# Two-layer transformer trunk with latent, window, differential and forget-gated attention

A Trainium2 kernel in Tile, and a series of changes to it. Each change is traced through the code, then its result is given.

The kernel runs two transformer layers over 1024 tokens held as two chunks of 512 columns, with features on the partitions. Matrix operands are split into a rounded `hi` and a remainder `lo`, and `kstep` sums three products per 128-row step in PSUM. Layer 0 starts with five latent projections inside `run` and then the rest of `first` through `project`; attention items then run through `pipe`, and `weave` interleaves them with further projections. Score blocks go into `S` tiles, `soft` turns them into probabilities `P`, `turn` transposes these, and `pv64` or `pv128` accumulate into an `o` tile. Every SBUF or PSUM tile takes one of its tag's slots at its first write and returns it after its last access; the framework derives all semaphores from the order in which the code writes and reads each tile.

## The inputs

The reference program's inputs, by name, type and shape:

~~~text
x: float32 [1, 1024, 1024]
c: float32 [1, 1024]
w_ada: float32 [2, 1024, 3072]
b_ada: float32 [2, 3072]
g_pre: float32 [2, 1024]
g_post: float32 [2, 1024]
ev_w_in: float32 [1, 1024, 2464]
ev_q_norm: float32 [1, 384]
ev_kv_norm: float32 [1, 256]
ev_w_uq: float32 [1, 384, 768]
ev_w_ukv: float32 [1, 256, 1024]
ev_sinks: float32 [1, 8]
ev_w_out: float32 [1, 1024, 1024]
od_w_in: float32 [1, 1024, 4104]
od_forget_bias: float32 [1, 8]
od_lambda: float32 [1, 4, 64]
od_subln: float32 [1, 128]
od_w_out: float32 [1, 1024, 1024]
~~~

## The kernel

This version passes the check below. Parts that the changes do not touch are left out, as marked.

~~~python
import math
from contextlib import ExitStack
import numpy as np
import concourse.bass as bass
import concourse.tile as tile
from concourse import mybir
from concourse._compat import with_exitstack
F32 = mybir.dt.float32
F32R = mybir.dt.float32r
I32 = mybir.dt.int32
BF16 = mybir.dt.bfloat16
AF = mybir.ActivationFunctionType
ALU = mybir.AluOpType
PSUM = bass.MemoryType.PSUM
DRAM = bass.MemoryType.DRAM
NEG = -1.0e30
BIG = 3.0e38
EPS = 1e-6
C = 512
LAM_INIT = 0.8 - 0.6 * math.exp(-0.3 * 1)
SC64 = 64 ** -0.5
SC96 = 96 ** -0.5
class Trunk:
    BUFS = dict(h=32, wr=2, wh=2, wl=2, ad=2, wx=6, qk=20, v=2, p=5, pt_h=2, pt_l=2, g=4, t=8, x8=2, sm=24)
    def __init__(self, ctx, tc, I, out):
        self.tc, self.nc, self.I, self.out = tc, tc.nc, I, out
        self.ctx = ctx
        self.sb = ctx.enter_context(tc.tile_pool(name="sb", bufs=1))
        self.ps = ctx.enter_context(tc.tile_pool(name="ps", bufs=1, space=PSUM))
        self.dr = ctx.enter_context(tc.tile_pool(name="dr", bufs=1, space=DRAM))
        self.sb2 = None
        self.BUFS = dict(self.BUFS)
        self.n = 0
        d = lambda name, shape: self.dr.tile(shape, F32, name=name, tag=name)
        self.x1d = d("x1d", [2, 128, 8, C])
        self.ogd = d("ogd", [2, 8, 2, 128, C])
        self.gd = d("gd", [8, 2, 128, C])
        self.qd = d("qd", [4, 128, 1024])
        self.qrd = d("qrd", [2, 128, 1024])
        self.kd = d("kd", [4, 128, 1024])
        self.krd = d("krd", [32, 1024])
        self.vd = d("vd", [5, 2, 128, C])
        self.wd = d("wd", [5, 2, 128, C])
        self.fd = d("fd", [8, 1024])
    EARLY = ("h", "wr", "wh", "wl", "t", "x8", "sm", "qk", "g")
    PE = mybir.EngineType.PE
    def t(self, tag, shape, dt=F32, bufs=None, pool=None):
        self.n += 1
        pool = pool or (self.sb if tag in self.EARLY else self.sb2)
        return pool.tile(shape, dt, name=f"{tag}_{self.n}", tag=tag, bufs=bufs or self.BUFS[tag])
    def tmp(self):
        return self.t("t", [128, C])
    def hl(self, tag):
        return self.t(tag, [128, C], F32R), self.t(tag, [128, C], F32R)
    def const(self, name, shape, dt=F32):
        return self.sb.tile(shape, dt, name=name, tag=name, bufs=1)
    PS = dict(S=2, pt=1, pj=2, o=1)
    def psum(self, tag):
        self.n += 1
        return self.ps.tile([128, 1024 if tag == "S" else C], F32, name=f"{tag}_{self.n}", tag=tag, bufs=self.PS[tag])
    def small(self, n=1):
        return self.t("sm", [128, 4])[:, :n]
    def split(self, hi, lo, src, lo_eng=None):
        nc = self.nc
        nc.scalar.activation(hi, src, AF.Copy)
        (lo_eng or nc.vector).tensor_tensor(out=lo, in0=src, in1=hi.bitcast(F32), op=ALU.subtract)
    def weight(self, ap, nk, m=128, pool=None):
        nc = self.nc
        tags = ("wh", "wl") if pool is None else ("wx", "wx")
        hi, lo = (self.t(g, [128, 8, 128], F32R, pool=pool) for g in tags)
        raw = self.t("wr", [128, 8, 128])[:, :nk, :m]
        nc.sync.dma_start(raw, ap)
        self.split(hi[:, :nk, :m], lo[:, :nk, :m], raw, nc.gpsimd)
        return hi, lo
    def bank(self, dense):
        if not dense:
            return self.psum("pj")
        self.turn_of = (self.turn_of + 1) % 3
        if self.turn_of == 0:
            self.pair = self.psum("S")
        return self.psum("pj") if self.turn_of == 2 else self.pair[:, self.turn_of * C:self.turn_of * C + C]
    turn_of = 2
    def kstep(self, p, w, k, h, first, last):
        nc = self.nc
        nc.tensor.matmul(p, w[0][:, k, :p.shape[0]], h[0], start=first, stop=False)
        nc.tensor.matmul(p, w[0][:, k, :p.shape[0]], h[1], start=False, stop=False)
        nc.tensor.matmul(p, w[1][:, k, :p.shape[0]], h[0], start=False, stop=last)
    def project(self, jobs, dense=False, mark=None, load=None):
        jobs = list(jobs)
        load = load or (lambda j: self.weight(j[0], j[1], j[2]))
        nxt = load(jobs[0])
        late = []
        for n, (_, _, m, parts, *_) in enumerate(jobs):
            w = nxt
            if n + 1 < len(jobs):
                nxt = load(jobs[n + 1])
            for k0, nk, src, use in parts:
                for ch in src:
                    cols = src[ch][0][0].shape[-1]
                    p = self.bank(dense)[:m, :cols]
                    for kc in range(nk):
                        self.kstep(p, w, k0 + kc, src[ch][kc], kc == 0, kc == nk - 1)
                        yield 0.65 * cols / C
                        if kc == 1 and late:
                            late.pop(0)()
                    f = use(ch, p)
                    if f:
                        late.append(f)
            if mark and mark(n):
                yield ("mark", mark(n))
        for f in late:
            f()
# ... lines 113 to 122 left out
    def rstd(self, s, n):
        nc = self.nc
        nb = s.shape[-1] // 128
        p = self.psum("pt")
        for b in range(nb):
            nc.tensor.matmul(p[:, b:b + 1], s[:, b * 128:b * 128 + 128], self.ones, start=True, stop=True)
        v, w, y = (self.small(nb) for _ in range(3))
        nc.vector.tensor_scalar(v, p[:, :nb], 1.0 / n, EPS, op0=ALU.mult, op1=ALU.add)
# ... lines 131 to 157 left out
    def setup2(self):
# ... lines 159 to 187 left out
        nc.sync.dma_start(self.rs, I["rs"])
    def ada(self, l, w, tiles, a, raw, quick=False, direct=8):
        nc = self.nc
        n = 128 * len(tiles)
        a = a[:, :n]
        rest = []
        for kc in range(8):
            r = raw()[:, :n]
            nc.sync.dma_start(r, w(kc))
            if kc >= direct:
                rest.append(r)
            elif kc and (quick or quick is None and kc % 2):
                nc.vector.scalar_tensor_tensor(out=a, in0=r, scalar=self.sc[:, kc:kc + 1], in1=a,
                                               op0=ALU.mult, op1=ALU.add)
            else:
                nc.scalar.activation(r if kc else a, r, AF.Copy, scale=self.sc[:, kc:kc + 1])
                if kc:
                    nc.gpsimd.tensor_tensor(out=a, in0=a, in1=r, op=ALU.add)
            yield 1.0
        with self.tc.high_priority(offset=60 if quick else 0):
            self.mod_tiles(l, tiles, a, rest, direct)
    def mod_tiles(self, l, tiles, a, rest, direct):
        nc = self.nc
        p = self.psum("pt")
        for j in range(len(tiles)):
            parts = [(r, self.sc[:, direct + i:direct + i + 1]) for i, r in enumerate(rest)] + [(a, self.ones)]
            for i, (r, f) in enumerate(parts):
                nc.tensor.matmul(p[:, j:j + 1], r[:, j * 128:j * 128 + 128], f, start=(i == 0), stop=(i == len(parts) - 1))
        runs = []
        for j, t in enumerate(tiles):
            if runs and t == runs[-1][1] + runs[-1][2] and t % 8:
                runs[-1][2] += 1
            else:
                runs.append([j, t, 1])
        for j, t, n in runs:
            m = self.mod[l][:, t:t + n]
            nc.vector.tensor_tensor(out=m, in0=p[:, j:j + n], in1=self.v_bada[:, l * 24 + t:l * 24 + t + n], op=ALU.add)
            if t // 8 == 1:
                nc.vector.scalar_tensor_tensor(out=m, in0=m, scalar=1.0, in1=self.v_gpre[:, l * 8 + t - 8:l * 8 + t - 8 + n],
                                               op0=ALU.add, op1=ALU.mult)
            elif t // 8 == 2:
                g = self.v_gpost[:, l * 8 + t - 16:l * 8 + t - 16 + n]
                nc.vector.scalar_tensor_tensor(out=m, in0=m, scalar=0.5, in1=g, op0=ALU.mult, op1=ALU.mult)
    def ada_behind(self):
        slot = lambda: self.t("ad", [128, C])
        for n in range(8):
            l, lo = ((0, 16), (1, 0), (1, 8), (1, 16))[n // 2]
            lo += 4 * (n % 2)
            yield from self.ada(l, lambda kc: self.I["wadab"][n, kc], range(lo, lo + 4), slot(), slot, True)
    def pre_norm(self, l, kc, x, r):
        nc = self.nc
        b, a = self.mod[l][:, kc:kc + 1], self.mod[l][:, 8 + kc:9 + kc]
        nc.vector.scalar_tensor_tensor(out=x, in0=x, scalar=a, in1=r, op0=ALU.mult, op1=ALU.mult)
        hi, lo = self.hl("h")
        if kc % 2:
            nc.scalar.activation(x, x, AF.Identity, bias=b)
            self.split(hi, lo, x, nc.gpsimd)
        else:
            nc.scalar.activation(hi, x, AF.Identity, bias=b)
            nc.vector.scalar_tensor_tensor(out=lo, in0=x, scalar=b, in1=hi.bitcast(F32),
                                           op0=ALU.add, op1=ALU.subtract)
        return hi, lo
    def rope(self, p, ch):
        nc = self.nc
        cs = slice(ch * C, ch * C + C)
        z, s = self.tmp(), self.tmp()
        nc.scalar.activation(z, p, AF.Copy)
        for i in range(4):
            a, b = 32 * i, 32 * (i ^ 1)
            nc.sync.dma_start(s[a:a + 32], z[b:b + 32])
        nc.vector.tensor_tensor(out=z, in0=z, in1=self.rc[:, cs], op=ALU.mult)
        nc.gpsimd.tensor_tensor(out=s, in0=s, in1=self.rs[:, cs], op=ALU.mult)
        nc.vector.tensor_tensor(out=z, in0=z, in1=s, op=ALU.add)
        return z
    def gate(self, p, dst):
        nc = self.nc
        th = self.tmp()
        nc.scalar.activation(th, p, AF.Tanh, scale=0.5)
        nc.vector.scalar_tensor_tensor(out=dst, in0=th, scalar=1.0, in1=p, op0=ALU.add, op1=ALU.mult)
    def spill(self, src, dst):
        z = self.tmp()
        self.nc.scalar.activation(z, src, AF.Copy)
        self.nc.sync.dma_start(dst, z)
    def copied(self, p, z=None):
        z = self.tmp()[:, :p.shape[-1]] if z is None else z
        self.nc.scalar.activation(z, p, AF.Copy)
        return z
    def turn_tokens(self, z):
        nc = self.nc
        pt = self.psum("pt")
        for i in range(4):
            nc.tensor.transpose(pt[:, i * 128:i * 128 + 128], z[:, i * 128:i * 128 + 128], self.ident)
        return pt
    def v_split(self, src, ch, V, heads, eng):
        nc = self.nc
        src = src.rearrange("p (b h d) -> p b h d", b=4, h=heads)
        hi = V[:, ch * 4:ch * 4 + 4, :, 0, :]
        lo = V[:, ch * 4:ch * 4 + 4, :, 1, :]
        for h in range(heads):
            self.split(hi[:, :, h], lo[:, :, h], src[:, :, h], eng)
    @staticmethod
    def rows(hh):
        return slice(64 * hh, 64 * hh + 64), slice(64 - 64 * hh, 128 - 64 * hh)
    def stack_q(self, src):
        nc = self.nc
        out = []
        for hh in range(2):
            r, s = self.rows(hh)
            Q = self.t("qk", [128, C], F32R)
            nc.scalar.activation(Q[r], src[r], AF.Copy)
            nc.vector.tensor_tensor(out=Q[s], in0=src[r], in1=Q[r].bitcast(F32), op=ALU.subtract)
            out.append((Q, Q[r]))
        return out
    def stack_k(self, src):
        nc = self.nc
        out = []
        L = self.t("qk", [128, C], F32R)
        for hh in range(2):
            r, s = self.rows(hh)
            K = self.t("qk", [128, C], F32R)
            nc.scalar.activation(K[r], src[r], AF.Copy)
            nc.sync.dma_start(K[s].bitcast(F32), K[r].bitcast(F32))
            nc.vector.tensor_tensor(out=L[r], in0=src[r], in1=K[r].bitcast(F32), op=ALU.subtract)
            out.append((K, L[r]))
        return out
    def scores(self, qs, ks, i, keys, S, causal=False):
        nc = self.nc
        b = (i % 4) * 128
        q = [a[:, b:b + 128] for a in qs[i // 4]]
        k0, k1 = keys
        o = 0
        while k0 < k1:
            e = min(k1, (k0 // 4 + 1) * 4)
            w = (e - k0) * 128
            s = slice((k0 % 4) * 128, (k0 % 4) * 128 + w)
            dst = S[:, o:o + w]
            more = causal and e == k1
            for n, (a, k) in enumerate(zip(q, ks[k0 // 4])):
                nc.tensor.matmul(dst, a, k[:, s], start=(n == 0), stop=(n == len(q) - 1 and not more))
            o += w
            k0 = e
            if more:
                nc.tensor.matmul(S[:, o - 128:o], self.identb, self.mask[:, 896:], start=False, stop=True)
    def room(self, alloc, j, share=0):
        tiles = {}
        def get(e):
            k = 0 if j < share else e
            if k not in tiles:
                tiles[k] = alloc()
            return tiles[k][:, e * C:e * C + C] if j < share else tiles[k]
        return get
    def soft(self, S, n, add, scale, P, init=BIG):
        nc = self.nc
        nm, l = self.small(), self.small()
        nc.vector.tensor_tensor_reduce(out=S[:, :n], in0=S[:, :n], in1=add, scale=-scale, scalar=init,
                                       op0=ALU.add, op1=ALU.min, accum_out=nm)
        nc.scalar.activation(P[:, :n], S[:, :n], AF.Exp, bias=nm, scale=-1.0, accum_out=l)
        return l, nm
    def normalise(self, P, l, n):
        nc = self.nc
        r = self.small()
        nc.vector.reciprocal(r, l)
        nc.vector.tensor_scalar(P[:, :n], P[:, :n], r, None, op0=ALU.mult)
    def turn(self, blocks):
        nc = self.nc
        pt = self.psum("pt")
        for n, b in enumerate(blocks):
            nc.tensor.transpose(pt[:, n * 128:n * 128 + 128], b, self.ident)
        w = 128 * len(blocks)
        hi, lo = self.t("pt_h", [128, C], F32R), self.t("pt_l", [128, C], F32R)
        self.split(hi[:, :w], lo[:, :w], pt[:, :w])
        return hi, lo
    def pv64(self, o, V, h, kb, hi, lo, cols, qcols, start, stop):
        nc = self.nc
        w = V[:, kb, h].rearrange("p a d -> p (a d)")
        nc.tensor.matmul(o[:, qcols], w, hi[:, cols], start=start, stop=False)
        nc.tensor.matmul(o[:, qcols], w, lo[:, cols], start=False, stop=stop)
    def pv128(self, o, V, h, kb, hi, lo, cols, qcols, start, stop):
        nc = self.nc
        nc.tensor.matmul(o[:, qcols], V[:, kb, 0, 0], hi[:, cols], start=start, stop=False)
        nc.tensor.matmul(o[:, qcols], V[:, kb, 0, 0], lo[:, cols], start=False, stop=False)
        nc.tensor.matmul(o[:, qcols], V[:, kb, 0, 1], hi[:, cols], start=False, stop=stop)
    def causal_groups(self, j, Ps, o, pv, cost, V, h):
        def group(g):
            k0, k1, last = 2 * g, 2 * g + 1, g == j
            n = 3 if last else 4
            def turn():
                blk = lambda i, k: Ps[i][:, k * 128:k * 128 + 128]
                return self.turn([blk(0, k0), blk(1, k0)] + ([] if last else [blk(0, k1)]) + [blk(1, k1)])
            def acc(hl):
                hi, lo = hl
                pv(o(), V(), h, k0, hi, lo, slice(0, 256), slice(0, 256), g == 0, False)
                if last:
                    pv(o(), V(), h, k1, hi, lo, slice(256, 384), slice(128, 256), False, True)
                else:
                    pv(o(), V(), h, k1, hi, lo, slice(256, 512), slice(0, 256), False, False)
            return turn, 0.109 * n, acc, cost * n
        return [group(g) for g in range(j + 1)]
    def finish64(self, o, h, g, dst):
        nc = self.nc
        t = self.tmp()
        r = slice(64 * h, 64 * h + 64)
        q = slice(64 - 64 * h, 128 - 64 * h)
        nc.scalar.activation(t[r], o[q], AF.Copy)
        nc.vector.tensor_tensor(out=t[r], in0=o[r], in1=t[r], op=ALU.add)
        nc.gpsimd.tensor_tensor(out=t[r], in0=t[r], in1=g[r], op=ALU.mult)
        nc.sync.dma_start(dst[r], t[r])
    def causal_items(self, c, h, scores, cost, add, scale, V, done, unit):
        o = []
        for j in (2 * c, 2 * c + 1):
            Ps = {}
            S_, P_ = self.room(lambda: self.psum("S"), j), self.room(lambda: self.t("p", [128, 1024]), j, 2)
            def s_op(i, e, Ps=Ps, S_=S_, P_=P_):
                n = 128 * (i + 1)
                S, P = S_(e), P_(e)
                scores(i, S)
                l, _ = self.soft(S, n, add(n), scale, P)
                self.normalise(P, l, n)
                Ps[e] = P
            def get(jj=j % 2):
                if not o:
                    o.append(self.psum("o"))
                return o[0][:, jj * 256:jj * 256 + 256]
            yield ([(lambda i=i, e=e, f=s_op: f(i, e), cost * (i + 1)) for e, i in enumerate((2 * j, 2 * j + 1))],
                   self.causal_groups(j, Ps, get, self.pv64, 0.109, V, h),
                   (lambda: done(o[0])) if j % 2 else None, 2, unit)
    def pipe(self, items):
        late = []
# ... lines 416 to 418 left out
        def fetch():
            for x in items:
                if isinstance(x[0], str):
                    yield x
                else:
                    queue.append([list(x[0])] + list(x[1:]))
                    return
        yield from fetch()
        for f, c in queue[0][0]:
            f()
            yield c * queue[0][4]
        queue[0][0] = []
        while queue:
            cur = queue[0]
            G, unit = cur[1], cur[4]
            for gi, (turn, tc_, acc, ac) in enumerate(G):
# ... lines 435 to 453 left out
                if prev:
                    yield from prev()
                def prev(acc=acc, st=st, ac=ac * unit, end=cur[2] if gi == len(G) - 1 else None):
                    acc(st)
                    if end:
                        f = end()
                        if isinstance(f, tuple):
                            yield f
                        elif f:
                            late.append(f)
                    yield ac
# ... lines 465 to 470 left out
    def load_gate(self, n, c):
        g = self.t("g", [128, C])
        self.nc.sync.dma_start(g, self.gd[n, c])
        return g
    def load_v(self, n):
        V = self.t("v", [128, 8, 2, 2, 64], F32R)
        for ch in range(2):
            z = self.tmp()
            self.nc.sync.dma_start(z, self.vd[n, ch])
            self.v_split(z, ch, V, 2, self.nc.gpsimd)
        return V
    def even_first(self, h, tables):
        nc, I = self.nc, self.I
        cn, kn = [[], []], [[], []]
        sq, rq, rk = {}, {}, {}
        def keep(i, n, g, dst, rs):
            def use(ch, p):
                hi, lo = self.hl("qk")
                dst[ch].append((hi, lo))
                s = self.tmp()
                nc.scalar.activation(s, p, AF.Square)
                nc.scalar.activation(hi, p, AF.Copy, scale=g[:, i:i + 1])
                nc.vector.scalar_tensor_tensor(out=lo, in0=p, scalar=g[:, i:i + 1], in1=hi.bitcast(F32),
                                               op0=ALU.mult, op1=ALU.subtract)
                if i == 0:
                    sq[n, ch] = s
                else:
                    nc.gpsimd.tensor_tensor(out=sq[n, ch], in0=sq[n, ch], in1=s, op=ALU.add)
                if i == n - 1:
                    return lambda: rs.__setitem__(ch, self.copied(self.rstd(sq[n, ch], 128 * n), self.t("g", [128, C])))
            return use
        def kr(ch, p):
            mc, _ = tables
            cs = slice(ch * C, ch * C + C)
            a, b, mk = self.tmp(), self.tmp(), self.tmp()
            nc.sync.dma_start(mk, I["mk"][:, cs])
            nc.vector.tensor_tensor(out=a[64:96], in0=p[64:96], in1=mc[64:96, cs], op=ALU.mult)
            nc.vector.tensor_tensor(out=b[64:96], in0=p[96:128], in1=mk[96:128], op=ALU.mult)
            nc.vector.tensor_tensor(out=a[64:96], in0=a[64:96], in1=b[64:96], op=ALU.add)
            nc.sync.dma_start(self.krd[:, cs], a[64:96])
        half = {}
        def qrope(w):
            def use(ch, p):
                mc, ms = tables
                cs = slice(ch * C, ch * C + C)
                t = self.tmp()
                nc.vector.tensor_tensor(out=t, in0=p, in1=rq[ch], op=ALU.mult)
                half[w, ch] = t
                if w == 1:
                    za, zb = half[0, ch], t
                    t0, t1 = self.tmp(), self.tmp()
                    nc.vector.tensor_tensor(out=t0, in0=za, in1=ms[:, cs], op=ALU.mult)
                    nc.gpsimd.tensor_tensor(out=t1, in0=zb, in1=ms[:, cs], op=ALU.mult)
                    nc.vector.tensor_tensor(out=za, in0=za, in1=mc[:, cs], op=ALU.mult)
                    nc.gpsimd.tensor_tensor(out=zb, in0=zb, in1=mc[:, cs], op=ALU.mult)
                    nc.vector.tensor_tensor(out=za, in0=za, in1=t1, op=ALU.subtract)
                    nc.vector.tensor_tensor(out=zb, in0=zb, in1=t0, op=ALU.add)
                    nc.sync.dma_start(self.qrd[0, :, cs], za)
                    nc.sync.dma_start(self.qrd[1, :, cs], zb)
            return use
        def to(d, r):
            def use(ch, p):
                z = self.tmp()
                nc.vector.tensor_tensor(out=z, in0=p, in1=r[ch], op=ALU.mult)
                nc.sync.dma_start(d[:, ch * C:ch * C + C], z)
            return use
        def v(n):
            def use(ch, p):
                z = self.tmp()
                nc.vector.tensor_tensor(out=z, in0=p, in1=rk[ch], op=ALU.mult)
                return lambda: self.spill(self.turn_tokens(z), self.vd[n, ch])
            return use
# ... lines 543 to 554 left out
    def gate_job(self, h, wn, n):
        def use(ch, p):
            g = self.tmp()
            self.gate(p, g)
            self.nc.sync.dma_start(self.gd[n, ch], g)
        return (self.I["wev"][wn], 8, 128, [(0, 8, {0: h[0], 1: h[1]}, use)])
# ... lines 561 to 577 left out
    def latent_items(self):
        nxt = self.load_latent(0, 0, 0)
        Vn = self.load_v(0)
        for hd in range(8):
            u, hh = divmod(hd, 2)
            qs, ks = {}, {}
            if hh == 0:
                yield ("need", f"g{u}")
                V = Vn
# ... lines 587 to 597 left out
    def load_twice(self, n, c, hh, lo):
# ... lines 599 to 603 left out
        Z = self.t("qk", [128, C], F32R)
# ... lines 605 to 608 left out
    def window_items(self):
        yield ("need", "kv")
        ks = [[], []]
        for c in range(2):
            L = self.t("qk", [128, C], F32R)
            for hh in range(2):
                ks[hh].append(self.load_twice(0, c, hh, L))
        V = self.load_v(4)
# ... lines 617 to 629 left out
    def window_item(self, u, c, hh, qs, ks, V, g):
# ... lines 631 to 634 left out
        def s_op():
            S = self.psum("S")
            P = self.t("p", [128, 1024])
            nm, l = self.small(4), self.small(4)
            parts = [(256 * n + (0 if c or n else 128), 256 * n + 256) for n in range(4)]
            for n, (a, b) in enumerate(parts):
                i = 4 * c + n
                self.scores(qs, ks, i, (max(i - 1, 0), i + 1), S=S[:, a:b])
            for n, (a, b) in enumerate(parts):
                nc.vector.tensor_tensor_reduce(out=S[:, a:b], in0=S[:, a:b], in1=self.smask[:, 256 - b + a:],
                                               scale=-SC64, scalar=nsink, op0=ALU.add, op1=ALU.min,
                                               accum_out=nm[:, n:n + 1])
            for n, (a, b) in enumerate(parts):
                nc.scalar.activation(P[:, a:b], S[:, a:b], AF.Exp, bias=nm[:, n:n + 1], scale=-1.0,
                                     accum_out=l[:, n:n + 1])
            e, rr = self.small(4), self.small(4)
            nc.scalar.activation(e, nm, AF.Exp, bias=sink)
            nc.vector.tensor_tensor(out=l, in0=l, in1=e, op=ALU.add)
            nc.vector.reciprocal(rr, l)
            for n, (a, b) in enumerate(parts):
                nc.vector.tensor_scalar(P[:, a:b], P[:, a:b], rr[:, n:n + 1], None, op0=ALU.mult)
            st["P"] = P
        def group(jj):
            j = 2 * c + jj
            def turn():
                b = lambda n: st["P"][:, (4 * jj + n) * 128:(4 * jj + n) * 128 + 128]
                return self.turn([b(1), b(2), b(3)] + ([b(0)] if j else []))
# ... lines 662 to 671 left out
        def done():
            self.finish64(st["o"], hh, g, self.ogd[0, 4 + u, c])
            return ("mark", "window0") if (u, hh, c) == (3, 1, 0) else None
        return [(s_op, 0.9)], [group(0), group(1)], done, 2, (1 / 21 if c else 1 / 130)
    def odd_unit(self, u, h):
# ... lines 677 to 680 left out
        def tiles(name):
            if name not in st:
                st[name] = [None, None]
            return st[name]
        def qk(name):
            def use(ch, p):
                tiles(name)[ch] = (self.stack_q if name == "q" else self.stack_k)(self.rope(p, ch) if diff else p)
            return use
        def v(ch, p):
            if ch == 0:
                st["V"] = self.t("v", [128, 8, heads, 2, 128 // heads], F32R)
            z, V = self.copied(p), st["V"]
            return lambda: self.v_split(self.turn_tokens(z), ch, V, heads, nc.vector)
        def g(ch, p):
            t = self.t("g", [128, C])
            self.gate(p, t)
            tiles("g")[ch] = t
        e = u % 4
        first = (0, 4, 8, 24) if diff else (12, 16, 20, 28)
        jobs = [lambda chs, f=f, use=use: (I["wod"][f + e], 8, 128, [(0, 8, {c: h[c] for c in chs}, use)])
                for f, use in zip(first, (qk("q"), qk("k"), v, g))]
        return jobs, lambda: (self.diff_items if diff else self.forget_items)(u, st)
    def diff_items(self, u, st):
        nc = self.nc
        for c in range(2):
            o = []
            for j in (2 * c, 2 * c + 1):
                Ps, maps = {}, {}
                S_, P_ = ([self.room(f, j) for _ in range(2)]
                          for f in (lambda: self.psum("S"), lambda: self.t("p", [128, 1024])))
                def s_op(e, i, m, Ps=Ps, maps=maps, S_=S_, P_=P_):
                    n = 128 * (i + 1)
                    S, P = S_[m](e), P_[m](e)
                    self.scores([a[m] for a in st["q"][:i // 4 + 1]], [a[m] for a in st["k"][:i // 4 + 1]], i, (0, i + 1),
                                S=S)
                    l, _ = self.soft(S, n, self.mask[:, 1024 - n:], SC64, P)
                    ri = self.small()
                    nc.vector.reciprocal(ri[:, :1], l)
                    if m == 0:
                        maps[e] = P, ri
                    else:
                        P1, r1 = maps[e]
                        nc.vector.tensor_tensor(out=ri[:, :1], in0=ri[:, :1], in1=self.nlam, op=ALU.mult)
                        nc.vector.tensor_scalar(P[:, :n], P[:, :n], ri[:, :1], None, op0=ALU.mult)
                        nc.vector.scalar_tensor_tensor(out=P1[:, :n], in0=P1[:, :n], scalar=r1[:, :1], in1=P[:, :n],
                                                       op0=ALU.mult, op1=ALU.add)
                        Ps[e] = P1
                def get(jj=j % 2, o=o):
                    if not o:
                        o.append(self.psum("o"))
                    return o[0][:, jj * 256:jj * 256 + 256]
                def done(c=c, o=o):
# ... lines 733 to 735 left out
                    def later():
                        r = self.rstd(s, 128)
                        nc.vector.scalar_tensor_tensor(out=z, in0=z, scalar=self.subl, in1=r, op0=ALU.mult, op1=ALU.mult)
                        nc.gpsimd.tensor_tensor(out=z, in0=z, in1=st["g"][c], op=ALU.mult)
                        nc.sync.dma_start(self.ogd[1, u, c], z)
                    return later
# ... lines 742 to 749 left out
        def use(ch, p):
            z, a, f = self.tmp()[:8], self.tmp()[:8], self.tmp()[:8]
            nc.scalar.activation(z, p, AF.Identity, bias=self.v_fb[:8])
            nc.scalar.activation(a, z, AF.Abs)
            nc.scalar.activation(a, a, AF.Tanh, scale=0.5)
            nc.vector.tensor_scalar(a, a, 0.5, 0.5, op0=ALU.mult, op1=ALU.add)
            nc.scalar.activation(a, a, AF.Ln)
            nc.vector.scalar_tensor_tensor(out=z, in0=z, scalar=0.0, in1=a, op0=ALU.min, op1=ALU.add)
            nc.vector.memset(a, 1.0)
            nc.vector.tensor_tensor_scan(f, a, z, 0.0 if ch == 0 else last, op0=ALU.mult, op1=ALU.add)
            if ch == 0:
                nc.vector.tensor_copy(last, f[:, C - 1:C])
            nc.vector.tensor_scalar(z, f, -8.0, None, op0=ALU.mult)
            nc.sync.dma_start(self.fd[:, ch * C:ch * C + C], z)
        return (self.I["wff"], 8, 8, [(0, 8, {0: h[0], 1: h[1]}, use)])
    def forget_items(self, u, st):
# ... lines 766 to 772 left out
        for c in range(2):
            for hh in range(2):
                def scores(i, S, hh=hh):
                    self.scores([a[hh] for a in st["q"][:i // 4 + 1]], [a[hh] for a in st["k"][:i // 4 + 1]], i,
                                (0, i + 1), causal=True, S=S)
                def done(o, c=c, hh=hh):
                    self.finish64(o, hh, st["g"][c], self.ogd[1, u, c])
                    return ("mark", "odd0") if (u, c, hh) == (7, 0, 1) else None
                yield from self.causal_items(c, hh, scores, 0.108, lambda n, f=fb[hh]: f[:, :n], SC64, lambda: st["V"], done,
                                             1 / 23)
    def odd_items(self, units):
        for u, (_, make) in enumerate(units):
            yield ("need", f"u{u}")
            yield from make()
            yield ("mark", f"a{u}")
    def mix_out(self, l, ch, dense, needs={}, parts=1):
        nc = self.nc
        src = []
        tile = {}
        def raws(u):
            if ch == 0:
                z = self.t("h", [128, C])
            elif l == 0 or u < 4:
                tag, n = ("x8", 2) if l == 0 else ("v", 4)
                if u % n == 0:
                    tile[0] = self.t(tag, [128, n * C])
                z = tile[0][:, u % n * C:u % n * C + C]
            else:
                z = self.t("g", [128, C]) if u < 6 else self.tmp()
            nc.sync.dma_start(z, self.ogd[l, u, ch])
            return z
        for u in range(8):
            if u in needs:
                yield ("need", needs[u])
            hi, lo = self.hl("h")
            self.split(hi, lo, raws(u))
            src.append((hi, lo))
        n = C // parts
        kept = {}
        def load(j):
            ft = j[4]
            if ft not in kept:
                w = self.weight(j[0], 8, 128, self.end if parts > 1 and 2 <= ft < 7 else None)
                if parts == 1 or ft < 2:
                    return w
                kept[ft] = w
            return kept[ft]
        for part in range(parts):
            ys = {}
            acc = self.t("qk", [128, C])[:, :n]
            cols = slice(part * n, part * n + n)
            order = range(8)[::-1 if part else 1]
            def use(i, p, ys=ys, acc=acc, order=order):
                y = self.t("qk", [128, C])[:, :n]
                nc.scalar.activation(y, p, AF.Copy, scale=self.mod[l][:, 16 + i:17 + i])
                s = self.tmp()[:, :n] if ys else acc
                nc.scalar.activation(s, p, AF.Square, scale=0.5)
                if ys:
                    (nc.vector if dense or len(ys) == 7 else nc.gpsimd).tensor_tensor(out=acc, in0=acc, in1=s, op=ALU.add)
                ys[i] = y
            part_src = [(hi[:, cols], lo[:, cols]) for hi, lo in src]
            yield from self.project([(self.I["wout"][l, ft], 8, 128, [(0, 8, {ft: part_src}, use)], ft) for ft in order],
                                    dense, load=load)
            self.outs[l, ch, part] = [ys[ft] for ft in range(8)], acc
    def residual(self, l, ch, part, parts, xin, xout):
        nc = self.nc
        ys, acc = self.outs[l, ch, part]
        n = C // parts
        cols = slice(part * n, part * n + n)
        r = self.copied(self.rstd(acc, 1024))
        for ft, y in enumerate(ys):
            if ft % 2 == 0:
                xx = self.t("x8", [128, 1024])[:, :2 * n].rearrange("p (a t) -> p a t", a=2)
                nc.sync.dma_start(xx, xin[ch, :, ft:ft + 2, cols])
            x = xx[:, ft % 2]
            nc.vector.tensor_tensor(out=y, in0=y, in1=r, op=ALU.mult)
            (nc.gpsimd if ft % 2 else nc.vector).tensor_tensor(out=y, in0=y, in1=x, op=ALU.add)
            nc.sync.dma_start(xout[ch, :, ft, cols], y)
        return ys
    @staticmethod
    def drain(g):
        for _ in g:
            pass
    @staticmethod
    def weave(main, fill):
        marks = set()
        side = [[main, 0.0], [fill, 0.0]]
        def step(k):
            x = next(side[k][0], None)
            if x is None:
                side[k][0] = None
            elif isinstance(x, float):
                side[k][1] += x
            elif x[0] == "mark":
                marks.add(x[1])
            else:
# ... lines 869 to 874 left out
    @staticmethod
    def scaled(g, f):
        for x in g:
            yield x * f if isinstance(x, float) else x
    @staticmethod
    def both(a, b, every):
        n = 0
        for c in a:
            yield c
            n += 1
            if n % every == 0:
                next(b, None)
    def run(self):
# ... lines 888 to 894 left out
        with self.tc.tile_pool(name="early", bufs=1) as early:
            xs = [[], []]
            def load_x(ch):
                for kc in range(8):
                    x = self.t("t" if (ch, kc) == (1, 7) else "h", [128, C])
                    nc.sync.dma_start(x, I["x"][ch, :, kc])
                    xs[ch].append(x)
# ... lines 902 to 905 left out
            K = 5
            done = [0] * K
            for q in range(4):
# ... lines 909 to 911 left out
                tiles = [2 * q, 2 * q + 1, 8 + 2 * q, 9 + 2 * q]
                self.drain(self.ada(0, lambda kc: I["wadaa"][q, kc], tiles, self.t("acc", [128, C], bufs=2, pool=early), raw, True, (8, 8, 8, 8)[q]))
                for j in first[len(ws):min(K, 2 * q + 2)]:
                    ws.append(self.weight(j[0], 8, 128, early if len(ws) > 1 else None))
                    banks.append(self.bank(True))
                with self.tc.high_priority(offset=60):
                    for kc in (2 * q, 2 * q + 1):
                        h[0].append(self.pre_norm(0, kc, xs[0][kc], r))
                for n, (w, p) in enumerate(zip(ws, banks)):
                    for k in range(done[n], 2 * q + 2):
                        self.kstep(p, w, k, h[0][k], k == 0, k == 7)
                    done[n] = 2 * q + 2
            for name in ("mc", "ms"):
                tables.append(self.t("x8", [128, 1024]))
                nc.sync.dma_start(tables[-1], I[name])
            late = [first[n][3][0][3](0, banks[n]) for n in range(K)]
            for kc in range(8):
                h[1].append(self.pre_norm(0, kc, xs[1][kc], r1))
            for n in range(K):
                p = self.bank(True)
                for k in range(8):
                    self.kstep(p, ws[n], k, h[1][k], k == 0, k == 7)
                late.append(first[n][3][0][3](1, p))
            for f in late:
                if f:
                    f()
            self.setup2()
        ctx = ExitStack()
        self.sb2 = ctx.enter_context(self.tc.tile_pool(name="sb2", bufs=1))
        behind = self.ada_behind()
        self.drain(self.both(self.project(first[K:], dense=True), behind, 6))
        def ropes(n):
            def use(ch, p):
                nc.sync.dma_start(self.wd[n, ch], self.rope(p, ch))
            return use
        def v(ch, p):
            z = self.copied(p)
            return lambda: self.spill(self.turn_tokens(z), self.vd[4, ch])
        hh = {0: h[0], 1: h[1]}
        full = lambda n, use: (I["wev"][n], 8, 128, [(0, 8, hh, use)])
        def fill():
            yield ("mark", "g0")
            yield ("mark", "g1")
            jobs = [(full(1, v), None), (full(0, ropes(0)), "kv"), (self.gate_job(h, 18, 2), "g2")]
            for u in range(4):
                jobs += [(full(2 + u, ropes(1 + u)), None), (self.gate_job(h, 6 + u, 4 + u), f"q{u}")]
                if u == 0:
                    jobs.append((self.gate_job(h, 19, 3), "g3"))
            yield from self.scaled(self.both(self.project([j for j, _ in jobs], mark=lambda n: jobs[n][1]), behind, 3), 1 / 125)
            self.drain(behind)
            yield from self.scaled(self.mix_out(0, 0, False, {4: "window0"}), 1 / 41.6)
        def main():
            n = 0
            win = self.window_items()
            for x in self.latent_items():
                yield x
                if isinstance(x[0], str):
                    continue
                n += 1
                if n >= 16 and n % 2 == 0 and n < 32:
                    for y in win:
                        yield y
                        if not isinstance(y[0], str):
                            break
            yield from win
        self.weave(self.pipe(main()), fill())
        h = [[], []]
        def to_odd(ch):
            ys = self.residual(0, ch, 0, 1, I["x"], self.x1d)
            r = self.copied(self.rstd(self.squares(ys), 1024))
            for kc, y in enumerate(ys):
                h[ch].append(self.pre_norm(1, kc, y, r))
        second = self.mix_out(0, 1, True)
        next(second)
        to_odd(0)
        self.drain(second)
        to_odd(1)
        units = [self.odd_unit(u, h) for u in range(8)]
        units[3][0].append(lambda chs: self.forget_sums(h))
        j0, j1 = units[0][0], units[1][0]
        self.drain(self.project([j([0]) for j in j0 + j1], dense=True))
# ... lines 993 to 1008 left out
        with self.tc.tile_pool(name="end", bufs=1) as self.end:
# ... lines 1010 to 1014 left out
VECS = [("c", 8), ("bada", 48), ("gpre", 16), ("gpost", 16), ("qn", 3), ("kvn", 2), ("subln", 1), ("fb", 1),
        ("sinks", 8)]
@with_exitstack
def trunk_kernel(ctx: ExitStack, tc: tile.TileContext, I, out):
    Trunk(ctx, tc, I, out).run()
def _tiles(w, cols):
    K = w.shape[0]
    w = w[:, cols].reshape(K // 128, 128, len(cols) // 128, 128)
    return np.ascontiguousarray(w.transpose(2, 1, 0, 3))
def _columns(v):
    return v.reshape(-1, 128).T
def _rope(dim):
    inv = np.float32(1.0) / np.power(np.float32(10000.0), np.arange(0, dim, 2, dtype=np.float32) / np.float32(dim),
                                     dtype=np.float32)
    ang = (np.arange(1024, dtype=np.float32)[:, None] * inv[None, :]).astype(np.float32)
    return np.cos(ang.astype(np.float64)), np.sin(ang.astype(np.float64))
def _layout(i):
# ... lines 1032 to 1069 left out
    out["rc"] = np.tile(c.T, (4, 1)).astype(f)
    out["rs"] = np.tile(np.concatenate([-s.T, s.T]), (2, 1)).astype(f)
    c, s = _rope(32)
    out["mc"] = np.tile(c.T, (8, 1)).astype(f)
    out["ms"] = np.tile(s.T, (8, 1)).astype(f)
    out["mk"] = np.tile(np.concatenate([-s.T, s.T]), (4, 1)).astype(f)
# ... lines 1076 to 1079 left out
def kernel(**inputs):
# ... lines 1081 to 1085 left out
    for name, a in _layout(inputs).items():
        a = np.ascontiguousarray(a)
        arrays[f"in_{name}_dram"] = a
        aps[name] = nc.dram_tensor(f"in_{name}_dram", a.shape, mybir.dt.from_np(a.dtype), kind="ExternalInput").ap()
    out = nc.dram_tensor("out_0_dram", (2, 128, 8, C), F32, kind="ExternalOutput").ap()
# ... lines 1091 to 1096 left out
~~~

## The check

Each version is built for the chip and then run in the instruction-level simulator with its race detector on. The run must end, and the outputs must be finite and agree with the reference within bounds. A version can fail by a data race (a PSUM bank conflict among them), a semaphore race, a deadlock, NaN or inf, wrong values, a read of memory that it has not written, or a refusal by the build. The simulator fills memory that was never written with NaN and refuses most reads of bytes that still belong to an earlier tile. Tile gives a tile its slot at its first write; tiles of one tag take their slots in the order in which the code first writes them, while other ready work may be reordered; a deadlock over slots is found when the kernel is built.

## Change 1, to the kernel above

~~~diff
--- before.py
+++ after.py
@@ -21,7 +21,7 @@
 SC64 = 64 ** -0.5
 SC96 = 96 ** -0.5
 class Trunk:
-    BUFS = dict(h=32, wr=2, wh=2, wl=2, ad=2, wx=6, qk=20, v=2, p=5, pt_h=2, pt_l=2, g=4, t=8, x8=2, sm=24)
+    BUFS = dict(h=32, wr=2, wh=2, wl=2, ad=2, wx=6, qk=19, v=2, p=6, pt_h=2, pt_l=2, g=4, t=8, x8=2, sm=24)
     def __init__(self, ctx, tc, I, out):
         self.tc, self.nc, self.I, self.out = tc, tc.nc, I, out
         self.ctx = ctx
@@ -229,11 +229,13 @@
                 g = self.v_gpost[:, l * 8 + t - 16:l * 8 + t - 16 + n]
                 nc.vector.scalar_tensor_tensor(out=m, in0=m, scalar=0.5, in1=g, op0=ALU.mult, op1=ALU.mult)
     def ada_behind(self):
-        slot = lambda: self.t("ad", [128, C])
+        ring, sums = self.t("v", [128, 4, C]), self.t("p", [128, 2, C])
+        raws = (ring[:, i % 4] for i in range(64))
         for n in range(8):
             l, lo = ((0, 16), (1, 0), (1, 8), (1, 16))[n // 2]
             lo += 4 * (n % 2)
-            yield from self.ada(l, lambda kc: self.I["wadab"][n, kc], range(lo, lo + 4), slot(), slot, True)
+            yield from self.ada(l, lambda kc: self.I["wadab"][n, kc], range(lo, lo + 4), sums[:, n % 2],
+                                lambda: next(raws), True)
     def pre_norm(self, l, kc, x, r):
         nc = self.nc
         b, a = self.mod[l][:, kc:kc + 1], self.mod[l][:, 8 + kc:9 + kc]
@@ -267,7 +269,7 @@
     def spill(self, src, dst):
         z = self.tmp()
         self.nc.scalar.activation(z, src, AF.Copy)
-        self.nc.sync.dma_start(dst, z)
+        self.nc.scalar.dma_start(dst, z)
     def copied(self, p, z=None):
         z = self.tmp()[:, :p.shape[-1]] if z is None else z
         self.nc.scalar.activation(z, p, AF.Copy)
@@ -339,9 +341,9 @@
     def soft(self, S, n, add, scale, P, init=BIG):
         nc = self.nc
         nm, l = self.small(), self.small()
-        nc.vector.tensor_tensor_reduce(out=S[:, :n], in0=S[:, :n], in1=add, scale=-scale, scalar=init,
+        nc.vector.tensor_tensor_reduce(out=P[:, :n], in0=S[:, :n], in1=add, scale=-scale, scalar=init,
                                        op0=ALU.add, op1=ALU.min, accum_out=nm)
-        nc.scalar.activation(P[:, :n], S[:, :n], AF.Exp, bias=nm, scale=-1.0, accum_out=l)
+        nc.scalar.activation(P[:, :n], P[:, :n], AF.Exp, bias=nm, scale=-1.0, accum_out=l)
         return l, nm
     def normalise(self, P, l, n):
         nc = self.nc
@@ -957,7 +959,7 @@
                 jobs += [(full(2 + u, ropes(1 + u)), None), (self.gate_job(h, 6 + u, 4 + u), f"q{u}")]
                 if u == 0:
                     jobs.append((self.gate_job(h, 19, 3), "g3"))
-            yield from self.scaled(self.both(self.project([j for j, _ in jobs], mark=lambda n: jobs[n][1]), behind, 3), 1 / 125)
+            yield from self.scaled(self.both(self.project([j for j, _ in jobs], mark=lambda n: jobs[n][1]), behind, 3), 1 / 135)
             self.drain(behind)
             yield from self.scaled(self.mix_out(0, 0, False, {4: "window0"}), 1 / 41.6)
         def main():
~~~

The change resizes `qk` and `p`, keeps the `ada_behind` data in one `v` tile and one `p` tile, lets `soft` write into `P`, issues the `spill` store from ScalarE, and alters a pacing factor. Two things are to be checked: whether nineteen `qk` slots cover the tiles live together, and whether the `v` slot held by `ring` is released without waiting on work behind later `load_v` tiles.

`VECS` lists `("qn", 3)` and `("kvn", 2)`, so `keep` serves five feature tiles, the `K = 5` jobs that `run` finishes itself. Each `use` takes `hi, lo = self.hl("qk")` once per chunk: 5 x 2 x 2 = 20 tiles. `dst[ch].append((hi, lo))` keeps them in `cn` and `kn` as operands for `self.project(first[K:], dense=True)`, written after all ten calls. With `qk=19` the tenth call's `hi` takes the last slot, and the `scalar_tensor_tensor` that first writes its `lo` finds none.

A `qk` slot returns only after the last projection that reads its tile. Those jobs draw weights from two `wh` and two `wl` slots in code order, and a job keeps its pair through both chunks. A job that reads chunk 1 of the fifth feature tile lacks that `lo`, so it cannot finish and give its weights back. The `lo` waits for the projections and the projections for the `lo`.

`ring` takes one of two `v` slots during that same `project`. The first `load_v` is written later, in `latent_items`, so the build deadlocks on `qk` before the `v` slots can matter.

Verdict: it deadlocks.

Result: the version deadlocked.

~~~text
DeadlockException: Deadlock detected!
Tile wh_214_1004 (needed by I-1008, InstActivation from kernel.py::65) is waiting for a slot of tag 'wh' of pool 'sb' (bufs=2); all of that tag's slots are held by wh_199_921, wh_202_927.
Tile wr_233_1149 (needed by I-1150, InstDMACopy from kernel.py::72) is waiting for a slot of tag 'wr' of pool 'sb' (bufs=2); all of that tag's slots are held by wr_216_1006, wr_224_1077.
Tile qk_170_780 (needed by I-784, InstTensorScalarPtr from kernel.py::495) is waiting for a slot of tag 'qk' of pool 'sb' (bufs=19); all of that tag's slots are held by qk_122_552, qk_123_553, qk_125_558, qk_126_559, qk_128_565, qk_129_566, qk_131_572, qk_132_573, qk_134_578, qk_135_579, qk_154_654, qk_155_655, qk_158_685, qk_159_686, qk_161_716, qk_162_717, qk_165_748, qk_166_749, qk_169_779.
[cut]
~~~

## Change 2, to the kernel above

~~~diff
--- before.py
+++ after.py
@@ -339,9 +339,9 @@
     def soft(self, S, n, add, scale, P, init=BIG):
         nc = self.nc
         nm, l = self.small(), self.small()
-        nc.vector.tensor_tensor_reduce(out=S[:, :n], in0=S[:, :n], in1=add, scale=-scale, scalar=init,
+        nc.vector.tensor_tensor_reduce(out=P[:, :n], in0=S[:, :n], in1=add, scale=-scale, scalar=init,
                                        op0=ALU.add, op1=ALU.min, accum_out=nm)
-        nc.scalar.activation(P[:, :n], S[:, :n], AF.Exp, bias=nm, scale=-1.0, accum_out=l)
+        nc.scalar.activation(P[:, :n], P[:, :n], AF.Exp, bias=nm, scale=-1.0, accum_out=l)
         return l, nm
     def normalise(self, P, l, n):
         nc = self.nc
@@ -396,7 +396,7 @@
         o = []
         for j in (2 * c, 2 * c + 1):
             Ps = {}
-            S_, P_ = self.room(lambda: self.psum("S"), j), self.room(lambda: self.t("p", [128, 1024]), j, 2)
+            S_, P_ = self.room(lambda: self.psum("S"), j, 2), self.room(lambda: self.t("p", [128, 1024]), j, 2)
             def s_op(i, e, Ps=Ps, S_=S_, P_=P_):
                 n = 128 * (i + 1)
                 S, P = S_(e), P_(e)
~~~

The change makes `soft` write its biased scores into `P` and exponentiate there, and lets the two row blocks of a short item in `causal_items` share one `S` tile. Two things are to be checked: whether each block's scores and accumulation flags stay within its own half of the shared `S` tile, and whether the `S` and `p` slots can always be granted in first-write order.

A short item has `j < 2`, so `i` is at most 3 and `n = 128 * (i + 1)` at most 512. `room` hands block `e` the slice `[:, e * C:e * C + C]` of a [128, 1024] fp32 tile: 2 KiB per partition, one bank per block. With at most four key blocks, `self.scores` passes its loop once, sets `start` on the first matmul only, and, where `causal` is set, adds the mask product onto the last 128 columns. The Trainium skill's page "PSUM — Partial Sum Buffer" states that such a start clears written-bits only in its output's bank, so neither block disturbs the other.

The `s_op` entries for `e` 0 and 1 are neighbours in the item's list. Block 0 takes one `S` and one `p` slot; block 1 finds both in `tiles` and needs only `sm` tiles. So the item never holds one `S` slot while asking for another.

The last reader of `S` also writes `P`, formerly the `Exp`, now the `tensor_tensor_reduce`, so `p` grants keep their order. `turn` reads `P` through `pt`, `pt_h` and `pt_l`, none of which needs `S`.

Verdict: it passes the check.

Result: the version passed the check.

## Change 3, on top of change 2

~~~diff
--- before.py
+++ after.py
@@ -396,7 +396,7 @@
         o = []
         for j in (2 * c, 2 * c + 1):
             Ps = {}
-            S_, P_ = self.room(lambda: self.psum("S"), j, 2), self.room(lambda: self.t("p", [128, 1024]), j, 2)
+            S_, P_ = self.room(lambda: self.psum("S"), j), self.room(lambda: self.t("p", [128, 1024]), j, 2)
             def s_op(i, e, Ps=Ps, S_=S_, P_=P_):
                 n = 128 * (i + 1)
                 S, P = S_(e), P_(e)
~~~

The change gives each row block in `causal_items` its own `S` tile again, while `P` stays shared for short items and `soft` still writes into `P`. Two things are to be checked: whether the `S` and `p` slots can be granted in first-write order with separate `S` tiles, and whether each block's `soft` writes stay inside its own half of the shared `P`.

`room(lambda: self.psum("S"), j)` has `share` 0, so each block allocates its own `S` tile. A block fills it with matmuls, and one `tensor_tensor_reduce` reads it and writes `P`; the `Exp` then works in `P` alone. An `S` slot is thus held from the score matmuls to one VectorE instruction, which needs slots only for its `P` and an `sm` tile. For `j < 2` block 1 uses the `P` tile that block 0 already obtained; for larger `j` each block takes one `p` slot. A `P` returns after `turn` has transposed it into `pt`, split into `pt_h` and `pt_l` for `pv64`. None of those steps takes an `S` slot. `turn` joins both blocks, so block 0's `P` also waits until block 1 has had its `S` slot. But `S` and `p` are granted in the same block order, each `S` goes back at its own reduce, and an item needs at most two of the five `p` slots, so every wait is on an earlier block or item and there is no circle.

With `j < 2`, `i` is at most 3 and `n` at most 512. `P_(e)` is columns `e * C` to `e * C + C`, 512 wide, and the reduce, the `Exp` and `normalise` all use `P[:, :n]` of that slice. `causal_groups` leaves out `blk(0, k1)` in the last group, so it reads only columns that its own block has written.

Verdict: it passes the check.

Result: the version passed the check.

## Change 4, on top of change 3

~~~diff
--- before.py
+++ after.py
@@ -21,7 +21,7 @@
 SC64 = 64 ** -0.5
 SC96 = 96 ** -0.5
 class Trunk:
-    BUFS = dict(h=32, wr=2, wh=2, wl=2, ad=2, wx=6, qk=20, v=2, p=5, pt_h=2, pt_l=2, g=4, t=8, x8=2, sm=24)
+    BUFS = dict(h=32, wr=2, wh=2, wl=2, ad=2, wx=6, qk=19, v=2, p=6, pt_h=2, pt_l=2, g=4, t=8, x8=2, sm=24)
     def __init__(self, ctx, tc, I, out):
         self.tc, self.nc, self.I, self.out = tc, tc.nc, I, out
         self.ctx = ctx
@@ -957,7 +957,7 @@
                 jobs += [(full(2 + u, ropes(1 + u)), None), (self.gate_job(h, 6 + u, 4 + u), f"q{u}")]
                 if u == 0:
                     jobs.append((self.gate_job(h, 19, 3), "g3"))
-            yield from self.scaled(self.both(self.project([j for j, _ in jobs], mark=lambda n: jobs[n][1]), behind, 3), 1 / 125)
+            yield from self.scaled(self.both(self.project([j for j, _ in jobs], mark=lambda n: jobs[n][1]), behind, 3), 1 / 135)
             self.drain(behind)
             yield from self.scaled(self.mix_out(0, 0, False, {4: "window0"}), 1 / 41.6)
         def main():
~~~

The change removes one `qk` slot, adds one `p` slot, and alters the pacing factor of the filler projections. Two things are to be checked: whether nineteen `qk` slots cover all the query, key and output tiles that must be live together, and whether the `sb` and `sb2` pools, with `ad` still present, fit in an SBUF partition.

`keep` is called for the three `qn` and two `kvn` feature tiles of `VECS`, and `run` evaluates these `K = 5` jobs itself: first on `banks[n]` for chunk 0, then on five further banks for chunk 1. Every evaluation opens a pair with `self.hl("qk")`, ten pairs, twenty tiles. `cn` and `kn` keep all of them for `project(first[K:], dense=True)`, which starts only after the tenth pair is written in code order. Nineteen slots cover nine pairs and the tenth `hi`; the tenth `lo`, first written by the `scalar_tensor_tensor` in `use`, must wait for a release.

A release needs the last up-projection on some feature tile. These jobs pass through two `wh` slots in code order and hold them over both chunks, and any job that reads chunk 1 of the fifth feature tile needs that very `lo`. Held weights stop the loads behind them, the last readers are never reached, and the circle is closed.

In bytes, `qk` gives up 2 KiB per partition and `p` takes 4 KiB, with 4 KiB of `ad` unchanged. Slots are shared only within a tag, so the sixth `p` slot cannot serve `qk`, and the circle stands whatever the pools sum to.

Verdict: it deadlocks.

Result: the version deadlocked.

~~~text
DeadlockException: Deadlock detected!
Tile wh_215_1005 (needed by I-1009, InstActivation from kernel.py::65) is waiting for a slot of tag 'wh' of pool 'sb' (bufs=2); all of that tag's slots are held by wh_199_921, wh_202_927.
Tile wr_240_1156 (needed by I-1157, InstDMACopy from kernel.py::72) is waiting for a slot of tag 'wr' of pool 'sb' (bufs=2); all of that tag's slots are held by wr_217_1007, wr_228_1081.
Tile qk_170_780 (needed by I-784, InstTensorScalarPtr from kernel.py::493) is waiting for a slot of tag 'qk' of pool 'sb' (bufs=19); all of that tag's slots are held by qk_122_552, qk_123_553, qk_125_558, qk_126_559, qk_128_565, qk_129_566, qk_131_572, qk_132_573, qk_134_578, qk_135_579, qk_154_654, qk_155_655, qk_158_685, qk_159_686, qk_161_716, qk_162_717, qk_165_748, qk_166_749, qk_169_779.
[cut]
~~~
